# A change to a kernel

A Trainium2 kernel in raw Bass. Each change is traced through the code before it is run; then its result is given, and at the end why.

## The inputs

From the reference program:

~~~python
D_MODEL = 1024
BATCH = 1
SEQ = 256
DEPTH = 1
DEC_BATCH = 1
DEC_SEQ = 256
PAST_LEN = 128
N_MOD = 6
D_SGU = D_MODEL
CHUNK = 128
SGU_HEADS = D_SGU // 128
SGU_HEAD_DIM = D_SGU // SGU_HEADS
D_POOL = D_MODEL
POOL_WINDOWS = (2, 4, 8, 16)
POOL_GROUPS = len(POOL_WINDOWS)
POOL_GROUP_DIM = D_POOL // POOL_GROUPS
N_BRANCH = 2
D_IN = 2 * D_SGU + D_POOL + N_BRANCH * D_MODEL
N_GROUPS = 4
EXPERTS_PER_GROUP = 8
N_EXPERTS = N_GROUPS * EXPERTS_PER_GROUP
TOP_K = 2
D_EXPERT = D_MODEL // 2
EXPERT_BLOCK = 128
ALPHA = (2.0 * DEPTH) ** 0.25
BETA = (8.0 * DEPTH) ** -0.25
LN_EPS = 1e-5
kernel_name = "hybrid_sgu_pool_hmoe_encoder"
_drawn_inputs = setup_inputs
def setup_inputs(seed: int = 0) -> dict:
    key = jax.random.key(seed)
    ks = jax.random.split(key, 32)
    def nrm(k, shape, scale):
        return jax.random.normal(k, shape, jnp.float32) * scale
    L, D = DEPTH, D_MODEL
    return {
        "x_prompt": nrm(ks[0], (BATCH, SEQ, D), 1.0),
        "x_sample": nrm(ks[1], (DEC_BATCH, DEC_SEQ, D), 1.0),
        "c_prompt": nrm(ks[2], (BATCH, D), 1.0),
        "c_sample": nrm(ks[3], (DEC_BATCH, D), 1.0),
        "w_mod": nrm(ks[4], (L, D, N_MOD * D), 0.5 * D ** -0.5),
        "b_mod": nrm(ks[5], (L, N_MOD * D), 0.01),
        "w_in": nrm(ks[6], (L, D, D_IN), D ** -0.5),
        "b_in": nrm(ks[7], (L, D_IN), 0.01),
        "w_spatial": nrm(ks[8], (L, SGU_HEADS, CHUNK, CHUNK), CHUNK ** -0.5),
        "b_spatial": 1.0 + nrm(ks[9], (L, SGU_HEADS, CHUNK), 0.1),
        "sgu_g": 1.0 + nrm(ks[10], (L, D_SGU), 0.05),
        "sgu_b": nrm(ks[11], (L, D_SGU), 0.01),
        "w_pool": nrm(ks[12], (L, POOL_GROUPS, POOL_GROUP_DIM, POOL_GROUP_DIM), POOL_GROUP_DIM ** -0.5),
        "pool_scale": 1.0 + nrm(ks[13], (L, D_POOL), 0.05),
        "w_branch_a": nrm(ks[14], (L, D_SGU, D), D_SGU ** -0.5),
        "w_branch_b": nrm(ks[15], (L, D_POOL, D), D_POOL ** -0.5),
        "w_out": nrm(ks[16], (L, D, D), BETA * D ** -0.5),
        "ln1_g": 1.0 + nrm(ks[17], (L, D), 0.05),
        "ln1_b": nrm(ks[18], (L, D), 0.01),
        "w_router_group": nrm(ks[19], (L, D, N_GROUPS), D ** -0.5),
        "b_router_group": nrm(ks[20], (L, N_GROUPS), 0.01),
        "w_router_expert": nrm(ks[21], (L, D, N_EXPERTS), D ** -0.5),
        "b_router_expert": nrm(ks[22], (L, N_EXPERTS), 0.01),
        "w_exp_gate": nrm(ks[23], (L, N_EXPERTS, D, D_EXPERT), D ** -0.5),
        "w_exp_up": nrm(ks[24], (L, N_EXPERTS, D, D_EXPERT), D ** -0.5),
        "w_exp_down": nrm(ks[25], (L, N_EXPERTS, D_EXPERT, D), BETA * D_EXPERT ** -0.5),
        "ln2_g": 1.0 + nrm(ks[26], (L, D), 0.05),
        "ln2_b": nrm(ks[27], (L, D), 0.01),
    }
def setup_inputs(seed=0):
    import zlib
    import numpy as np
    out = dict(_drawn_inputs(seed))
    spreads = {}
    factors = {'b_mod': 8.0,
     'b_in': 8.0,
     'b_spatial': 8.0,
     'sgu_g': 22.994,
     'sgu_b': 64.0,
     'pool_scale': 8.0,
     'ln1_b': 5.219,
     'b_router_group': 57.491,
     'b_router_expert': 51.264,
     'ln2_b': 6.241}
    for name, (base, spread) in spreads.items():
        noise = np.random.default_rng([zlib.crc32(name.encode()), seed]).standard_normal(out[name].shape)
        drawn = base * np.exp(spread * noise) if base else spread * noise
        out[name] = __import__('jax').numpy.asarray(drawn.astype(out[name].dtype))
    for name, factor in factors.items():
        out[name] = (out[name] * factor).astype(out[name].dtype)
    return out
~~~

## The kernel

This version passes the check below. Parts that the changes do not touch are left out, as marked.

~~~python
import concourse.bass as bass
from concourse import mybir
from contextlib import ExitStack
D = 1024
REQ = 2
SEQ = 256
TOK = REQ * SEQ
KC = D // 128
TILES = TOK // 128
HALF = 64
D_IN = 5 * D
NEXP = 32
NGRP = 4
# ... lines 14 to 16 left out
CAP = 64
ASSIGN = 2 * TOK
FURTHER = ASSIGN // CAP
# ... lines 20 to 22 left out
ALPHA = 2.0 ** 0.25
EPS = 1e-5
# ... lines 25 to 31 stand in the diff
                   w_exp_gate, w_exp_up, w_exp_down, ln2_g, ln2_b, consts, y_prompt, y_sample):
# ... lines 33 to 38 stand in the diff
        base = (nc.sbuf_base + 63) // 64 * 64
        def at(name, shape, dt, off):
            return nc.alloc_sbuf_tensor_at(name, shape, dt, offset=base + off)
        def sem(name):
            return ctx.enter_context(nc.semaphore(name))
        K = 1024
        SLOT = 48 * K
        R0 = 3 * SLOT
        S0 = R0 + 16 * K
# ... lines 48 to 56 left out
        raw = at("raw", [128, 2, KC, 512], f32, SLOT)
        modraw0 = at("modraw0", [128, 4, 4, 512], f32, SLOT)
        m_b = at("m_b", [128, KC, TOK], f32, SLOT + 32 * K)
        modraw = at("modraw", [128, 2, 4, 512], f32, SLOT + 32 * K)
        h_hi = at("h_hi", [128, KC, TOK], f32r, 2 * SLOT)
# ... lines 62 to 67 stand in the diff
        n_t = at("n_t", [128, KC, TOK], f32, R0)
        wp_raw = at("wp_raw", [128, 4, 2, 256], f32, R0)
        bs_bc = at("bs_bc", [128, 8, 128], f32, R0 + 8 * K)
        res = at("res", [128, TILES, D], f32, R0)
        cst = at("cst", [128, C_END], f32, S0)
        pcol = at("pcol", [128, 64], f32, S0 + 2432)
        mod_t = at("mod_t", [128, 6, KC, REQ], f32, S0 + 2688)
        scale1p = at("scale1p", [128, KC, REQ], f32, S0 + 3072)
        silu_c = at("silu_c", [128, REQ, KC], f32, S0 + 3136)
        st = at("st", [128, TILES, 2, 6], f32, S0 + 3200)
        mv = at("mv", [128, TILES, 2], f32, S0 + 3392)
        mv2 = at("mv2", [128, TILES, 2], f32, S0 + 3552)
        rs = at("rs", [128, 8, TILES], f32, S0 + 3424)
        modrow = at("modrow", [128, 3, 512], f32, S0 + 3584)
# ... lines 82 to 96 left out
        d32 = [at(f"d32_{i}", [128, TOK], f32, T0 + 16896 + 2048 * i) for i in range(2)]
        d_hi = at("d_hi", [128, 2, TOK], f32r, T0 + 20992)
        d_lo = at("d_lo", [128, 2, TOK], f32r, T0 + 25088)
        g32 = [at(f"g32_{i}", [128, TOK], f32, T0 + 29184 + 2048 * i) for i in range(2)]
        ln1_bc = at("ln1_bc", [128, 2, D], f32, T0)
        h2 = at("h2", [128, TILES, D], f32, T0 + 8192)
        h2_t = [at(f"h2_t{i}", [128, KC, 128], f32, T0 + 24576 + 4096 * i) for i in range(2)]
        wr = at("wr", [128, KC, NGRP + NEXP], f32, T0 + 33280)
        Q0 = T0 + 34432
# ... lines 106 to 112 stand in the diff
        q = [at(f"q{i}", [128, TILES, EPG], f32, Q0 + 2784 + 128 * i) for i in range(7)]
        q1 = at("q1", [128, 16, TILES], f32, Q0 + 3680)
        prod = at("prod", [128, TILES, NEXP], f32, T0 + 1024)
# ... lines 116 to 118 left out
        before_m = at("before_m", [128, 2, 128], bf16, T0 + 512)
# ... lines 120 to 133 left out
        B = [ctx.enter_context(nc.psum_tensor(f"bank{i}", [128, 512], f32)) for i in range(8)]
        Z = B[0:2]
        TR = B[2:4]
        MX = B[4:6]
# ... lines 138 to 140 left out
        ident = cst[:, C_ID:C_ID + 128]
# ... lines 142 to 148 left out
        s_w = [sem(f"s_w{i}") for i in range(2)]
        s_bs = sem("s_bs")
# ... lines 151 to 156 stand in the diff
        s_zero = sem("s_zero")
        s_scat = sem("s_scat")
# ... lines 159 to 163 left out
        pe_blk = sem("pe_blk")
        pe_tr = sem("pe_tr")
# ... lines 166 to 169 left out
        pe_bc = sem("pe_bc")
# ... lines 171 to 174 left out
        act_z = sem("act_z")
        act_dhi = sem("act_dhi")
        act_wphi = sem("act_wphi")
        act_pt = sem("act_pt")
        act_phi = sem("act_phi")
# ... lines 180 to 185 stand in the diff
        dve_c = sem("dve_c")
        dve_pro = sem("dve_pro")
        dve_st = sem("dve_st")
        dve_n = sem("dve_n")
        dve_row = sem("dve_row")
        dve_row0 = sem("dve_row0")
        dve_col = sem("dve_col")
        dve_aff = sem("dve_aff")
        dve_hlo = sem("dve_hlo")
        dve_wlo = sem("dve_wlo")
        dve_z = sem("dve_z")
        dve_tr = sem("dve_tr")
# ... lines 198 to 204 left out
        dve_m = sem("dve_m")
        dve_mlo = sem("dve_mlo")
        dve_h2 = sem("dve_h2")
# ... lines 208 to 239 left out
            def did(self, ins):
                ins.then_inc(self.s, 1)
                self.n += 1
                return self.n
            def sync(self):
                self.e.wait_ge(self.s, self.n)
# ... lines 246 to 262 left out
        def _(sp):
# ... lines 264 to 293 left out
            def load_gate_up(e, s):
                if isinstance(e, int) and e == NEXP - 1:
                    for chunks, loaded in ((slice(0, KC // 2), e_half), (slice(KC // 2, KC), e_gu[s])):
                        sp.dma_start(gate_w[s][:, chunks, :], gate_src(w_exp_gate, e)[:, chunks, :]).then_inc(loaded, 16)
                        sp.dma_start(up_w[s][:, chunks, :], gate_src(w_exp_up, e)[:, chunks, :]).then_inc(loaded, 16)
                    return
                sp.dma_start(gate_w[s][:, :, :], gate_src(w_exp_gate, e)).then_inc(e_gu[s], 16)
                sp.dma_start(up_w[s][:, :, :], gate_src(w_exp_up, e)).then_inc(e_gu[s], 16)
            def load_down(e, s):
                sp.dma_start(down_w[s][:, :, :], gate_src(w_exp_down, e)).then_inc(e_dn[s], 16)
# ... lines 304 to 316 stand in the diff
                sp.dma_start(xrows[s][:, :], half_rows(off)).then_inc(e_x[s], 16)
            def offset(e):
# ... lines 319 to 332 left out
            def load_further_rows(e):
                more = sp.value_load(tab[0:1, 1, bass.ds(e, 1)], min_val=0, max_val=7)
                first = sp.value_load(tab[0:1, 2, bass.ds(e, 1)], min_val=0, max_val=FURTHER)
# ... lines 336 to 361 left out
        def _(pool):
# ... lines 363 to 382 left out
            for n in range(8):
# ... lines 384 to 399 left out
                for r in range(REQ):
                    edges.append((src[:, r, 8 - w // 2:8], C_EDGE + 16 * g, w // 2))
                    if w > 2:
                        first = 8 - w // 2 + SEQ - w // 2 + 1
# ... lines 404 to 407 left out
                part, c, width = edges[-1]
# ... lines 409 to 411 left out
            pool.dma_start(sgu_bc[:, 1, :], sgu_b[0, :].partition_broadcast(128)).then_inc(s_sgu, 16)
# ... lines 413 to 416 left out
            for k in range(LAST_ROW // 512):
                pool.wait_ge(pe_blk, 22 + 3 * k)
                pool.dma_start(round_y[512 * k:512 * k + 512, :].rearrange("(p r) (h n) -> p (r h) n", p=128, h=2), zeroes).then_inc(s_zero, 16)
            pool.wait_ge(s_zero, 16 * (LAST_ROW // 512))
            pool.wait_ge(dve_a, 8)
# ... lines 422 to 429 stand in the diff
                for i in range(TILES):
                    pool.indirect_dma_start(packed_x[0:ASSIGN, :], bass.IndirectOffsetOnAxis(pos[:, j, i:i + 1], 0),
                                            h2[:, i, :], None, bounds_check=ASSIGN - 1, oob_is_err=False).then_inc(s_scat, 16)
            pool.wait_ge(dve_rt, 3)
            def store(y, turn, done, rows):
                row = turn * CAP
                pool.dma_start(round_y[bass.ds(row, rows), 0:512], y[0:rows, :]).then_inc(done, 16)
                pool.dma_start(round_y[bass.ds(row, rows), 512:1024], y[64:64 + rows, :]).then_inc(done, 16)
            def expert(e, s):
                off = pool.value_load(tab[0:1, 0, bass.ds(e, 1)], min_val=0, max_val=ASSIGN)
                more = pool.value_load(tab[0:1, 1, bass.ds(e, 1)], min_val=0, max_val=7)
                first = pool.value_load(tab[0:1, 2, bass.ds(e, 1)], min_val=0, max_val=FURTHER)
# ... lines 442 to 494 left out
        def _(pe):
            def mm(out, lhsT, rhs, start=True, stop=True):
                return pe.matmul(out, lhsT, rhs, start=start, stop=stop, skip_group_check=True)
# ... lines 498 to 507 left out
            def mod_cols(g, j):
                for k in range(4):
                    c = 4 * j + k
                    x = mm(COLS[j][:, 2 * c:2 * c + 2], modrow[32 * j:32 * j + 2, g, 128 * k:128 * k + 128],
                           ident[32 * j:32 * j + 2, 32 * j:32 * j + 2])
                x.then_inc(pe_modcol, 1)
# ... lines 514 to 532 left out
            def block_at(b, i, mov_hi, mov_lo, freed, count, fresh=None):
                pe.wait_ge(act_whi, b + 1)
                pe.wait_ge(dve_wlo, b + 1)
                if freed is not None:
                    pe.wait_ge(freed, count)
                for kc in range(KC):
                    if fresh is not None and kc == KC - 1:
                        pe.wait_ge(fresh[0], KC)
                        pe.wait_ge(fresh[1], KC)
                    mm(Z[i][:, :], w_hi[i][:, kc, :], mov_lo[:, kc, :], start=(kc == 0), stop=False)
                    mm(Z[i][:, :], w_hi[i][:, kc, :], mov_hi[:, kc, :], start=False, stop=False)
                    x = mm(Z[i][:, :], w_lo[i][:, kc, :], mov_hi[:, kc, :], start=False, stop=(kc == KC - 1))
                x.then_inc(pe_blk, 1)
            def transposes(k, zs, trs):
                pe.wait_ge(act_z, zs)
                if trs is not None:
                    pe.wait_ge(dve_tr, trs)
                for c in range(TILES):
                    x = pe.transpose(TR[k][:, 128 * c:128 * c + 128], g32[k][:, 128 * c:128 * c + 128], ident)
                x.then_inc(pe_tr, 1)
# ... lines 553 to 583 left out
            for n in range(8):
# ... lines 585 to 591 left out
                if n == 0:
                    pe.wait_ge(dve_row, 1)
# ... lines 594 to 600 stand in the diff
            with pe.Fori(2, 4) as t:
                for k in range(2):
                    block_at(16 + 2 * t + k, k, h_hi, h_lo, act_z, 16 + 2 * t + k - 1)
# ... lines 604 to 624 left out
            for k in range(2):
                block_at(48 + k, k, a_hi, a_lo, act_z, 39 + k)
# ... lines 627 to 642 stand in the diff
                    g, j = ch_id // 4, ch_id % 4
# ... lines 644 to 652 stand in the diff
                for hb in range(2):
                    if i:
# ... lines 655 to 675 stand in the diff
            for back in range(1, TILES):
# ... lines 677 to 702 left out
            def expert(e, s, turn, last=False):
# ... lines 704 to 721 left out
                first = pe.value_load(tab[0:1, 2, bass.ds(e, 1)], min_val=0, max_val=16)
                def further_round(turns):
# ... lines 724 to 730 left out
                    down(hid_t_x, s, B[5], x_sem)
                with pe.If(more > 0):
# ... lines 733 to 737 left out
                    with pe.If(more > 1):
                        with pe.Fori(1, more) as r:
# ... lines 740 to 745 stand in the diff
                    x = mm(B[3][CAP * c:CAP * c + CAP, :], sel[0][:, i, :], h2[:, i, 512 * c:512 * c + 512],
# ... lines 747 to 765 left out
        def _(act):
            def copy(out, in_, scale=1.0):
                return act.activation(out, in_, ACT.Copy, scale=scale)
# ... lines 769 to 792 left out
            def run(seg, n, evac=None):
                b = 8 * seg + n
                if evac:
                    act.wait_ge(pe_blk, b + 1)
                    evac(n, n % 2, b)
                if b + 2 < NBLK:
                    split_hi(b + 2)
# ... lines 800 to 866 left out
            def ev_u(n, i, b):
                if n >= 2:
                    act.wait_ge(dve_a, n - 1)
                act.activation(g32[i][:, :], Z[i][:, :], ACT.Gelu_apprx_tanh, bias=pcol[:, n:n + 1]).then_inc(act_z, 1)
# ... lines 871 to 875 left out
            for n in range(8):
# ... lines 877 to 913 stand in the diff
                copy(x_first[:, 512 * c:512 * c + 512], B[3][CAP * c:CAP * c + CAP, :]).then_inc(act_sel, 1)
            act.wait_ge(dve_h2, TILES)
            copy(res[:, :, :], res[:, :, :], scale=ALPHA).then_inc(act_res, 1)
            def round_(sm, banks, sgb, ht, y, n, ones, stored, count):
# ... lines 918 to 920 left out
                copy(ht[:, :, :].rearrange("p f c -> p (f c)"), banks[2][:, 0:FC * CAP]).then_inc(sm["ht"], 1)
# ... lines 922 to 928 left out
            def expert(e, s, turn):
                round_(m_sem, (B[0], B[1], B[3]), sg, hid_t, yout[s], e, 0, y_st[s],
                       None if isinstance(turn, int) and turn == 0 else 32 * turn)
                more = act.value_load(tab[0:1, 1, bass.ds(e, 1)], min_val=0, max_val=7)
                first = act.value_load(tab[0:1, 2, bass.ds(e, 1)], min_val=0, max_val=FURTHER)
                with act.If(more > 0):
                    with act.Fori(0, more) as r:
                        turns = act.snap(first + r)
                        round_(x_sem, (B[4], B[5], B[7]), sg_x, hid_t_x, yout_x, turns, 1, x_st, 32 * turns + 16)
# ... lines 938 to 941 left out
                    expert(3 * t + k, k, t)
# ... lines 943 to 949 stand in the diff
                x = copy(y_second[i][:, :], y_second[i][:, :], scale=route_w[:, 1, i:i + 1])
                if i == 0:
                    x.then_inc(f_t, 1)
                else:
                    copy(y_first[i][:, :], y_first[i][:, :], scale=route_w[:, 0, i:i + 1]).then_inc(f_w, 1)
            root(0)
            for i in range(2):
                act.wait_ge(dve_nb, 1)
                act.activation(y_first[i][:, :], y_first[i][:, :], ACT.Identity, scale=rs[:, 2, i:i + 1],
                               bias=rs[:, 4, i:i + 1]).then_inc(act_f, 1)
# ... lines 960 to 966 left out
        def _(dve):
            ch = Chain(dve, dve_c)
            def link(ins):
                ch.did(ins)
                ch.sync()
            sq = [0]
            def rstd(first, w):
                c = slice(first, first + w)
                ch.sync()
                dve.tensor_scalar(rs[:, 0, c], mv[:, c, 1], EPS, None, ALU.add).then_inc(dve_st, 1)
                sq[0] += 1
                dve.wait_ge(act_sq, sq[0])
                link(dve.reciprocal(rs[:, 2, c], rs[:, 1, c]))
                link(dve.tensor_tensor(rs[:, 3, c], rs[:, 2, c], rs[:, 2, c], ALU.mult))
                link(dve.tensor_tensor(rs[:, 3, c], rs[:, 3, c], rs[:, 0, c], ALU.mult))
                link(dve.tensor_scalar(rs[:, 3, c], rs[:, 3, c], -0.5, 1.5, ALU.mult, ALU.add))
                link(dve.tensor_tensor(rs[:, 2, c], rs[:, 2, c], rs[:, 3, c], ALU.mult))
# ... lines 984 to 1009 left out
            def mod_cols(g, tiles):
                cols = mod_t[:, :, :, :].rearrange("p v k r -> p (v k r)")
                for j in range(tiles):
                    dve.wait_ge(pe_modcol, 4 * g + j + 1)
                    x = dve.tensor_copy(cols[:, 32 * g + 8 * j:32 * g + 8 * j + 8], COLS[j][:, 8 * j:8 * j + 8])
                x.then_inc(dve_col, 1)
            def split_lo(b):
                u = b // 4
                par = b % 2
                dve.wait_ge(act_whi, b + 1)
                dve.tensor_tensor(w_lo[par][:, :, :], raw[:, u % 2, :, 128 * (b % 4):128 * (b % 4) + 128],
                                  w_hi[par][:, :, :].bitcast(f32), ALU.subtract).then_inc(dve_wlo, 1)
# ... lines 1022 to 1094 left out
            for n in range(8):
# ... lines 1096 to 1105 left out
                if n == 3:
                    dve.wait_ge(dve_row, 2)
# ... lines 1108 to 1110 left out
                    x.then_inc(dve_row, 1)
                if n in (4, 5):
                    if n == 4:
# ... lines 1114 to 1121 stand in the diff
                if n == 7:
                    v_norm(0)
            for n in range(8):
                b = 24 + n
                split_lo(b + 1)
                dve.wait_ge(pe_blk, b + 1)
                dve.wait_ge(act_z, 16 + n + 1)
                dve.tensor_tensor(m_b[:, n, :], Z[n % 2][:, :], m_b[:, n, :], ALU.mult).then_inc(dve_z, 1)
# ... lines 1130 to 1135 left out
            for n in range(8):
# ... lines 1137 to 1146 left out
                dve.wait_ge(act_z, 24 + n + 1)
                dve.tensor_tensor(d32[n % 2][:, :], d32[n % 2][:, :], g32[n % 2][:, :], ALU.mult).then_inc(dve_a, 1)
            for n in range(8):
                split_lo(41 + n)
# ... lines 1151 to 1159 stand in the diff
                    dve.wait_ge(dve_mlo, n - 1)
# ... lines 1161 to 1194 stand in the diff
                                                       op0=ALU.subtract, op1=ALU.mult))
            def bias1(i, gained):
                row = res[:, i, :]
                dve.wait_ge(dve_c, gained)
                return ch.did(dve.scalar_tensor_tensor(out=row, in0=row, scalar=rs[:, 2, i:i + 1], in1=ln1_bc[:, 1, :],
                                                       op0=ALU.mult, op1=ALU.add))
            def variance2(i, biased):
                dve.wait_ge(dve_c, biased)
                for hb in range(2):
                    read = ch.did(dve.bn_stats(st[:, i, hb, :], res[:, i, 512 * hb:512 * hb + 512]))
                dve.wait_ge(dve_c, read)
                aggregated = ch.did(dve.bn_aggr(mv2[:, i, :], st[:, i, :, :].rearrange("p a b -> p (a b)")))
                dve.wait_ge(dve_c, aggregated)
# ... lines 1208 to 1253 stand in the diff
            def col(k, w):
                return q1[:, k, :].rearrange("p (i a) -> p i a", a=1).broadcast_to([128, TILES, w])
            def first_max(src, w, kmax, kidx, tmp, out):
                link(dve.tensor_reduce(q1[:, kmax, :], src, AX.X, ALU.max))
                link(dve.tensor_tensor(tmp, src, col(kmax, w), ALU.is_equal))
# ... lines 1259 to 1266 stand in the diff
            dve.tensor_tensor(q1[:, 6:10, :].rearrange("p g i -> p i g"), lgg, col(0, NGRP), ALU.subtract).then_inc(dve_st, 1)
            link(dve.tensor_tensor(seltmp[:, :, :, :], lg[:, :, NGRP:].rearrange("p i (g e) -> p i g e", g=NGRP),
# ... lines 1269 to 1273 left out
            dve.tensor_tensor(q1[:, 11, :], q1[:, 13, :], q1[:, 10, :], ALU.subtract).then_inc(dve_st, 1)
            for j, oh in enumerate((q[4], q[6])):
                for i in range(TILES):
                    ch.did(dve.tensor_tensor(
                        onehot[:, j, i, :].rearrange("p (g e) -> p g e", g=NGRP),
                        q[1][:, i, 0:NGRP].rearrange("p (g a) -> p g a", a=1).broadcast_to([128, NGRP, EPG]),
                        oh[:, i, :].rearrange("p (a e) -> p a e", a=1).broadcast_to([128, NGRP, EPG]), ALU.mult))
# ... lines 1281 to 1293 stand in the diff
                link(dve.tensor_reduce(q1[:, j, :], prod[:, :, :], AX.X, ALU.add))
                x = dve.tensor_copy(pos[:, j, :], q1[:, j, :])
# ... lines 1296 to 1302 left out
            dve.tensor_tensor(sel[0][:, :, :], sel[0][:, :, :], sel[1][:, :, :], ALU.add).then_inc(dve_sel, 1)
# ... lines 1304 to 1323 left out
            link(dve.tensor_tensor(rounds[:, 4, :], earlier, rounds[:, 3, :], ALU.subtract))
            link(dve.tensor_copy(tab[0:1, 3:5, 0:NEXP], rounds[0:1, 3:5, :]))
# ... lines 1326 to 1332 stand in the diff
                link(dve.tensor_reduce(q1[:, j, :], prod[:, :, :], AX.X, ALU.add))
                x = dve.tensor_copy(pos_y[:, j, :], q1[:, j, :])
# ... lines 1335 to 1339 left out
            dve.tensor_copy(x_t[0][:, :, :].rearrange("p k c -> p (k c)"), B[2][:, :]).then_inc(m_sem["xt"], 1)
# ... lines 1341 to 1344 left out
            def expert(e, s, last=False):
# ... lines 1346 to 1350 left out
                more = dve.value_load(tab[0:1, 1, bass.ds(e, 1)], min_val=0, max_val=7)
                first = dve.value_load(tab[0:1, 2, bass.ds(e, 1)], min_val=0, max_val=16)
                with dve.If(more > 0):
                    with dve.Fori(0, more) as r:
                        turns = dve.snap(first + r)
                        dve.wait_ge(x_sem["xtr"], turns + 2)
                        join_halves(x_t_x, B[6]).then_inc(x_sem["xt"], 1)
                        dve.wait_ge(x_sem["silu"], turns + 1)
                        dve.tensor_tensor(hid_x[:, :], B[4][CAP:128, :], sg_x[:, :], ALU.mult).then_inc(x_sem["hid"], 1)
            with dve.Fori(0, 10) as t:
                for k in range(3):
# ... lines 1362 to 1368 stand in the diff
                y = y_first[i]
                if i == 0:
# ... lines 1371 to 1375 left out
                for c, bank in enumerate((B[0], B[2])):
                    part = y[:, 512 * c:512 * c + 512]
# ... lines 1378 to 1396 left out
            def newton(c, behind):
                dve.wait_ge(dve_c, behind)
                link(dve.tensor_tensor(rs[:, 3, c], rs[:, 2, c], rs[:, 2, c], ALU.mult))
                return ch.did(dve.tensor_tensor(rs[:, 3, c], rs[:, 3, c], rs[:, 0, c], ALU.mult))
            def newton_end(c, behind):
                dve.wait_ge(dve_c, behind)
                link(dve.tensor_scalar(rs[:, 3, c], rs[:, 3, c], -0.5, 1.5, ALU.mult, ALU.add))
                link(dve.tensor_tensor(rs[:, 2, c], rs[:, 2, c], rs[:, 3, c], ALU.mult))
# ... lines 1405 to 1411 stand in the diff
            pair = slice(0, 2)
            variance(pair, seen)
            y2 = gated(2)
            inverted = reciprocal_root(pair, roots + 1)
# ... lines 1416 to 1428 left out
            inverted = reciprocal_root(pair, roots + 2)
# ... lines 1430 to 1476 left out
~~~

## The check

Each version is built for the chip and then run in the instruction-level simulator with its race detector on. The run must end, and the outputs must be finite and agree with the reference within bounds. A version can fail by a data race, a semaphore race, a deadlock, NaN or inf, wrong values, a read of memory that it has not written, or a refusal by the build. The simulator fills memory that was never written with NaN and refuses most reads of bytes that still belong to an earlier tile. The race detector takes semaphore waits and drains, with what follows from them, as order. Queue order serves between TensorE's matmuls and transposes, except in the row-tile case below; on another engine it does not order a compute instruction's write after an earlier compute instruction's read, whatever the distance. It also counts as data races, when nothing orders them, two engines on one PSUM bank and 32-partition quadrant, reads included; two matmuls from different row tiles of one tiling mode into one bank and quadrant; and two Pool instructions in which different Q7 cores both read or both write the same 16 partitions, the cores being counted from each operand's start partition. A wait on an engine's compute instruction covers its earlier compute instructions. Most reads of SBUF or PSUM bytes last written under another tensor's name are refused, padding included.

## Change 1, to the kernel above

~~~diff
--- before.py
+++ after.py
@@ -25,7 +25,7 @@
 BIG = -3.0e38
 C_ID, C_LT, C_ONE, C_SEL, C_EDGE, C_IOTA, C_END = 0, 128, 256, 384, 512, 576, 608
 SEG_V, SEG_P, SEG_GB, SEG_WB, SEG_U, SEG_GA, SEG_WA, SEG_WO = range(8)
-NBLK = 64
+NBLK = 56
 def hybrid_encoder(nc, x_prompt, x_sample, c_prompt, c_sample, w_mod, b_mod, w_in, b_in, w_spatial,
                    b_spatial, sgu_g, sgu_b, w_pool, pool_scale, w_branch_a, w_branch_b, w_out,
                    ln1_g, ln1_b, w_router_group, b_router_group, w_router_expert, b_router_expert,
@@ -33,6 +33,7 @@
     bf16, f32, f32r, i32, u32 = mybir.dt.bfloat16, mybir.dt.float32, mybir.dt.float32r, mybir.dt.int32, mybir.dt.uint32
     ALU, ACT, AX = mybir.AluOpType, mybir.ActivationFunctionType, mybir.AxisListType
     packed_x = nc.dram_tensor("packed_x", (ASSIGN + 8 * CAP, D), f32).ap()
+    mod_rows_d = nc.dram_tensor("mod_rows_d", (2, 2, REQ, 2, 512), f32).ap()
     round_y = nc.dram_tensor("round_y", (ROUNDS * CAP, D), f32).ap()
     ctx = ExitStack()
     with ctx:
@@ -62,6 +63,13 @@
         h_lo = at("h_lo", [128, KC, TOK], f32r, 2 * SLOT + 16 * K)
         w_hi = [at(f"w_hi{i}", [128, KC, 128], f32r, 2 * SLOT + 32 * K + i * 8 * K) for i in range(2)]
         w_lo = [at(f"w_lo{i}", [128, KC, 128], f32r, 2 * SLOT + 36 * K + i * 8 * K) for i in range(2)]
+        wo_hi = [[at(f"wo_hi{c}{j}", [128, 2, 512], f32r, o) for j, o in enumerate(places)] for c, places in enumerate((
+            [S0 + 9728 + 20992 + 4096 * j for j in range(3)] + [2 * SLOT + 32 * K], [32 * K + 4096 * j for j in range(4)]))]
+        wo_lo = [at(f"wo_lo{c}", [128, KC, 512], f32r, SLOT + 16 * K * c) for c in range(2)]
+        first_half = [at(f"first_half{i}", [128, 512], f32, SLOT + (32 + 2 * i) * K) for i in range(2)]
+        second_half = at("second_half", [128, 512], f32, SLOT + 36 * K)
+        gate1_bc, shift2_bc, scale2_bc = (at(n, [128, D], f32, 2 * SLOT + (36 + 4 * v) * K)
+                                          for v, n in enumerate(("gate1_bc", "shift2_bc", "scale2_bc")))
         ln2_bc = at("ln2_bc", [128, 2, D], f32, 2 * SLOT)
         y_first = [at(f"y_first{i}", [128, D], f32, 2 * SLOT + (8 + 4 * i) * K) for i in range(TILES)]
         y_second = [at(f"y_second{i}", [128, D], f32, 2 * SLOT + (24 + 4 * i) * K) for i in range(TILES)]
@@ -106,7 +114,6 @@
         br_bc = at("br_bc", [128, NGRP + NEXP], f32, Q0)
         lg = at("lg", [128, TILES, NGRP + NEXP], f32, Q0 + 160)
         onehot = at("onehot", [128, 2, TILES, NEXP], f32, Q0 + 736)
-        st8 = at("st8", [128, TILES, KC, 6], f32, Q0 + 736)
         both = at("both", [128, TILES + 1, NEXP], bf16, Q0 + 1760)
         place = at("place", [128, TILES, NEXP], f32, T0)
         seltmp = at("seltmp", [128, TILES, NGRP, EPG], f32, Q0 + 2272)
@@ -151,6 +158,9 @@
         s_wp = sem("s_wp")
         s_sgu = sem("s_sgu")
         s_xres = sem("s_xres")
+        s_rows = sem("s_rows")
+        s_gate1 = sem("s_gate1")
+        s_mod2 = sem("s_mod2")
         s_ln1 = sem("s_ln1")
         s_wr = sem("s_wr")
         s_ln2 = sem("s_ln2")
@@ -180,6 +190,14 @@
         act_ahi = sem("act_ahi")
         act_mhi = sem("act_mhi")
         act_sq = sem("act_sq")
+        act_wohi = sem("act_wohi")
+        act_half = sem("act_half")
+        act_alpha = sem("act_alpha")
+        dve_wolo = sem("dve_wolo")
+        dve_half = sem("dve_half")
+        pool_gated = sem("pool_gated")
+        pool_half = sem("pool_half")
+        pe_out = sem("pe_out")
         act_rt = sem("act_rt")
         act_res = sem("act_res")
         act_f = sem("act_f")
@@ -304,13 +322,15 @@
             def load_expert(e, s):
                 load_gate_up(e, s)
                 load_down(e, s)
-            sp.wait_ge(pe_blk, 56)
-            sp.wait_ge(dve_m, 8)
-            load_expert(0, 0)
-            sp.wait_ge(dve_wlo, NBLK)
-            load_expert(1, 1)
             sp.wait_ge(pe_blk, NBLK)
-            load_expert(2, 2)
+            load_gate_up(0, 0)
+            sp.wait_ge(pe_out, 2 * TILES)
+            load_down(0, 0)
+            load_gate_up(1, 1)
+            load_gate_up(2, 2)
+            sp.wait_ge(dve_h2, TILES)
+            load_down(1, 1)
+            load_down(2, 2)
             def half_rows(off):
                 return packed_x[bass.ds(off, CAP), :].rearrange("r (h n) -> (r h) n", h=2)
             def load_rows(s, off):
@@ -422,8 +442,26 @@
             for r, x in enumerate((x_prompt, x_sample)):
                 pool.dma_start(res[HALF * r:HALF * r + HALF, :, :],
                                x[0, :, :].rearrange("(i p) d -> p i d", p=HALF)).then_inc(s_xres, 16)
+            pool.wait_ge(dve_row, 3)
+            for j in range(4):
+                pool.dma_start(mod_rows_d[:, j // 2, :, j % 2, :].rearrange("g r n -> r g n"),
+                               modrow[32 * j:32 * j + 2, 1:3, :]).then_inc(s_rows, 16)
             pool.dma_start(ln1_bc[:, 0, :], ln1_g[0, :].partition_broadcast(128)).then_inc(s_ln1, 16)
             pool.dma_start(ln1_bc[:, 1, :], ln1_b[0, :].partition_broadcast(128)).then_inc(s_ln1, 16)
+            pool.wait_ge(s_rows, 64)
+            pool.wait_ge(pe_blk, NBLK)
+            for table, g, v, loaded in ((gate1_bc, 0, 0, s_gate1), (shift2_bc, 0, 1, s_mod2), (scale2_bc, 1, 0, s_mod2)):
+                for r in range(REQ):
+                    pool.dma_start(table[HALF * r:HALF * r + HALF, :],
+                                   mod_rows_d[g, v, r, :, :].rearrange("c n -> (c n)").partition_broadcast(HALF)).then_inc(loaded, 16)
+            pool.wait_ge(s_gate1, 32)
+            pool.wait_ge(act_alpha, 1)
+            for i in range(TILES):
+                part = first_half[i % 2][:, :]
+                pool.wait_ge(act_half, i + 1)
+                pool.tensor_tensor(part, part, gate1_bc[:, 0:512], ALU.mult).then_inc(pool_gated, 1)
+                pool.wait_ge(pool_gated, i + 1)
+                pool.tensor_tensor(res[:, i, 0:512], res[:, i, 0:512], part, ALU.add).then_inc(pool_half, 1)
             pool.wait_ge(dve_rt, 2)
             pool.wait_ge(dve_h2, TILES)
             for j in range(2):
@@ -594,7 +632,6 @@
                 mod_unit(modraw[:, n % 2, :, :], n)
             for k in range(2):
                 block_at(16 + k, k, h_hi, h_lo, act_z, 15 + k)
-                mod_cols(1, k)
             for k in range(2):
                 block_at(18 + k, k, h_hi, h_lo, act_z, 17 + k)
             pooled(3)
@@ -627,16 +664,29 @@
             with pe.Fori(0, 3) as t:
                 for k in range(2):
                     block_at(50 + 2 * t + k, k, a_hi, a_lo, dve_z, 8 + 2 * t + k + 1)
+            def out_half(i, c):
+                bank = B[2 * (i % 2) + c]
+                tokens = slice(128 * i, 128 * i + 128)
+                if i >= 2:
+                    pe.wait_ge((act_half, dve_half)[c], i - 1)
+                for kc in range(KC):
+                    if i == 0 and kc % 2 == 0:
+                        pe.wait_ge(act_wohi, 4 * c + kc // 2 + 1)
+                        pe.wait_ge(dve_wolo, 4 * c + kc // 2 + 1)
+                    if i == 0 and c == 0 and kc == KC - 1:
+                        pe.wait_ge(act_mhi, KC)
+                        pe.wait_ge(dve_mlo, KC)
+                    hi, lo = wo_hi[c][kc // 2][:, kc % 2, :], wo_lo[c][:, kc, :]
+                    mm(bank[:, :], h_hi[:, kc, tokens], lo, start=(kc == 0), stop=False)
+                    mm(bank[:, :], h_hi[:, kc, tokens], hi, start=False, stop=False)
+                    x = mm(bank[:, :], h_lo[:, kc, tokens], hi, start=False, stop=(kc == KC - 1))
+                x.then_inc(pe_out, 1)
+            pe.wait_ge(dve_z, 16)
             pe.wait_ge(act_mhi, KC - 1)
             pe.wait_ge(dve_mlo, KC - 1)
-            block_at(56, 0, h_hi, h_lo, dve_z, 15, fresh=(act_mhi, dve_mlo))
-            block_at(57, 1, h_hi, h_lo, dve_z, 16)
-            transposes(0, 41, 7)
-            with pe.Fori(1, 4) as t:
-                for k in range(2):
-                    block_at(56 + 2 * t + k, k, h_hi, h_lo, act_z, 39 + 2 * t + k)
-                    transposes(1 - k, 40 + 2 * t + k, 6 + 2 * t + k)
-            transposes(1, 48, 14)
+            for i in range(TILES):
+                for c in range(2):
+                    out_half(i, c)
             def broadcast(vec, banks):
                 for c in range(2):
                     ch_id = 2 * vec + c
@@ -644,9 +694,6 @@
                     x = mm(banks[c][:, :], cst[32 * j:32 * j + 2, C_SEL:C_SEL + 128], modrow[32 * j:32 * j + 2, g, :])
                 x.then_inc(pe_bc, 1)
             pe.wait_ge(dve_row, 3)
-            pe.wait_ge(dve_col, 2)
-            broadcast(4, (B[4], B[5]))
-            broadcast(3, (B[6], B[7]))
             pe.wait_ge(s_wr, 64)
             def h2_transposes(i):
                 pe.wait_ge(dve_h2, i + 1)
@@ -655,21 +702,20 @@
                         pe.wait_ge(act_rt, 2 * i - 1 + hb)
                     for k in range(4):
                         kc = 4 * hb + k
-                        x = pe.transpose(TR[hb][:, 128 * k:128 * k + 128], h2[:, i, 128 * kc:128 * kc + 128], ident)
+                        x = pe.transpose(MX[hb][:, 128 * k:128 * k + 128], h2[:, i, 128 * kc:128 * kc + 128], ident)
                     x.then_inc(pe_rt, 1)
-            pe.wait_ge(dve_tr, 16)
             for i in range(TILES):
                 h2_transposes(i)
                 for kc in range(KC):
                     if kc % 4 == 0:
                         pe.wait_ge(act_rt, 2 * i + kc // 4 + 1)
-                    x = mm(B[0][:, 64 * i:64 * i + NGRP + NEXP], h2_t[i % 2][:, kc, :], wr[:, kc, :], start=(kc == 0), stop=(kc == KC - 1))
+                    x = mm(B[6][:, 64 * i:64 * i + NGRP + NEXP], h2_t[i % 2][:, kc, :], wr[:, kc, :], start=(kc == 0), stop=(kc == KC - 1))
                 x.then_inc(pe_lg, 1)
             pe.wait_ge(dve_rt, 1)
             before, every = before_m[:, 0, :], before_m[:, 1, :]
             def count(first, last, lhsT, src, start=False, stop=False):
                 w = last - first + 1
-                return mm(B[1][:, NEXP * first:NEXP * (last + 1)], lhsT,
+                return mm(B[7][:, NEXP * first:NEXP * (last + 1)], lhsT,
                           both[:, src:src + w, :].rearrange("p i n -> p (i n)"), start=start, stop=stop)
             count(0, 4, every, 0, start=True)
             count(0, 3, before, 1)
@@ -740,6 +786,7 @@
                             pe.wait_ge(x_x, 16 * (others + r))
                             pe.sem_inc(pe_go, 1)
                             further_round(pe.snap(first + r))
+            pe.wait_ge(dve_half, TILES)
             pe.wait_ge(dve_sel, 1)
             for i in range(TILES):
                 for c in range(2):
@@ -877,37 +924,50 @@
                 run(SEG_GA, n, ev_ga)
                 if n == 0:
                     a_high(7)
+            def wo_high(c, j):
+                act.wait_ge(s_w[c], 16 * 8)
+                copy(wo_hi[c][j][:, :, :], raw[:, c, 2 * j:2 * j + 2, :]).then_inc(act_wohi, 1)
             for n in range(8):
                 run(SEG_WA, n)
                 act.wait_ge(dve_m, n + 1)
-                copy(h_hi[:, n, :], d32[n % 2][:, :]).then_inc(act_mhi, 1)
-            def ev_o(n, i, b):
-                act.wait_ge(pe_tr, 8 + n - 1)
-                for r in range(REQ):
-                    x = act.activation(g32[i][:, :].rearrange("p (i r n) -> p i r n", i=TILES, r=REQ)[:, :, r, :],
-                                       Z[i][:, SEQ * r:SEQ * r + SEQ].rearrange("p (i n) -> p i n", i=TILES), ACT.Copy,
-                                       scale=mod_t[:, 2, n, r:r + 1])
-                x.then_inc(act_z, 1)
-            act.wait_ge(dve_col, 2)
-            for n in range(8):
-                run(SEG_WO, n, ev_o)
-            act.wait_ge(dve_st, 3)
-            act.activation(rs[:, 1, :], rs[:, 0, :], ACT.Sqrt).then_inc(act_sq, 1)
+                copy(h_hi[:, n, :].rearrange("p (i r q) -> p r i q", i=TILES, r=REQ),
+                     d32[n % 2][:, :].rearrange("p (r i q) -> p r i q", i=TILES, r=REQ)).then_inc(act_mhi, 1)
+                if n == 2:
+                    act.wait_ge(s_xres, 32)
+                    copy(res[:, :, 0:512], res[:, :, 0:512], scale=ALPHA).then_inc(act_alpha, 1)
+                if 4 <= n < 7:
+                    wo_high(0, n - 4)
+                if n == 7:
+                    act.wait_ge(pe_blk, NBLK - 1)
+                    wo_high(0, 3)
+            for j in range(4):
+                wo_high(1, j)
+            def root1(i):
+                act.wait_ge(dve_st, 3 + 2 * i)
+                act.activation(rs[:, 1, i:i + 1], rs[:, 0, i:i + 1], ACT.Sqrt).then_inc(act_sq, 1)
+            def first_out(i):
+                act.wait_ge(pe_out, 2 * i + 1)
+                if i >= 2:
+                    act.wait_ge(pool_half, i - 1)
+                copy(first_half[i % 2][:, :], B[2 * (i % 2)][:, :]).then_inc(act_half, 1)
             def root2(i):
-                act.wait_ge(dve_st, 4 + i)
+                act.wait_ge(dve_st, 4 + 2 * i)
                 act.activation(rs[:, 6, i:i + 1], rs[:, 5, i:i + 1], ACT.Sqrt).then_inc(act_sq, 1)
-            root2(0)
+            first_out(0)
             for i in range(TILES):
+                root1(i)
                 if i + 1 < TILES:
-                    root2(i + 1)
+                    first_out(i + 1)
+                root2(i)
+            for i in range(TILES):
                 for hb in range(2):
                     act.wait_ge(pe_rt, 2 * i + hb + 1)
                     if i >= 2:
                         act.wait_ge(pe_lg, i - 1)
-                    copy(h2_t[i % 2][:, 4 * hb:4 * hb + 4, :], TR[hb][:, :].rearrange("p (k n) -> p k n", k=4)).then_inc(act_rt, 1)
-            act.wait_ge(dve_st, 8)
+                    copy(h2_t[i % 2][:, 4 * hb:4 * hb + 4, :], MX[hb][:, :].rearrange("p (k n) -> p k n", k=4)).then_inc(act_rt, 1)
+            act.wait_ge(dve_st, 11)
             act.activation(q1[:, 2:6, :].rearrange("p k i -> p (k i)"), q1[:, 6:10, :].rearrange("p k i -> p (k i)"), ACT.Exp).then_inc(act_rt, 1)
-            act.wait_ge(dve_st, 9)
+            act.wait_ge(dve_st, 12)
             act.activation(q1[:, 12, :], q1[:, 11, :], ACT.Exp).then_inc(act_rt, 1)
             act.wait_ge(pe_sel, 1)
             for c in range(2):
@@ -943,7 +1003,7 @@
             expert(30, 0, 10)
             expert(31, 1, 10)
             def root(k):
-                act.wait_ge(dve_st, 10 + k)
+                act.wait_ge(dve_st, 13 + k)
                 act.activation(rs[:, 1, 2 * k:2 * k + 2], rs[:, 0, 2 * k:2 * k + 2], ACT.Sqrt).then_inc(act_sq, 1)
             for i in range(TILES):
                 act.wait_ge(f_g[i], 32)
@@ -1114,8 +1174,6 @@
                         dve.wait_ge(dve_tr, 8)
                     stats(v_nat[:, 2 * n - 8, :], 2 * n - 8)
                     stats(v_nat[:, 2 * n - 7, :], 2 * n - 7)
-                if n == 5:
-                    mod_cols(1, 2)
                 if n == 6:
                     rstd(0, TILES)
                     dve.wait_ge(s_sgu, 32)
@@ -1151,9 +1209,16 @@
                 if n == 0:
                     a_low(7)
             dve.wait_ge(dve_alo, 8)
+            def wo_low(c, j):
+                dve.wait_ge(act_wohi, 4 * c + j + 1)
+                dve.tensor_tensor(wo_lo[c][:, 2 * j:2 * j + 2, :], raw[:, c, 2 * j:2 * j + 2, :],
+                                  wo_hi[c][j][:, :, :].bitcast(f32), ALU.subtract).then_inc(dve_wolo, 1)
+            def by_tile(row):
+                return row.rearrange("p (i r q) -> p r i q", i=TILES, r=REQ)
             for n in range(8):
                 b = 48 + n
-                split_lo(b + 1)
+                if b + 1 < NBLK:
+                    split_lo(b + 1)
                 dve.wait_ge(pe_blk, b + 1)
                 dve.wait_ge(act_z, 32 + n + 1)
                 if n >= 2:
@@ -1161,34 +1226,31 @@
                 dve.tensor_tensor(g_a[:, n, :], Z[n % 2][:, :], g_a[:, n, :], ALU.mult).then_inc(dve_z, 1)
                 dve.wait_ge(dve_z, 8 + n + 1)
                 dve.tensor_tensor(d32[n % 2][:, :], g_a[:, n, :], m_b[:, n, :], ALU.add).then_inc(dve_m, 1)
+                if n >= 5:
+                    wo_low(0, n - 5)
                 dve.wait_ge(act_mhi, n + 1)
-                dve.tensor_tensor(h_lo[:, n, :], d32[n % 2][:, :], h_hi[:, n, :].bitcast(f32), ALU.subtract).then_inc(dve_mlo, 1)
-            def block_stats(n):
-                dve.wait_ge(dve_tr, 8 + n + 1)
-                for i in range(TILES):
-                    ch.did(dve.bn_stats(st8[:, i, n, :], res[:, i, 128 * n:128 * n + 128]))
+                dve.tensor_tensor(by_tile(h_lo[:, n, :]), d32[n % 2][:, :].rearrange("p (r i q) -> p r i q", i=TILES, r=REQ),
+                                  by_tile(h_hi[:, n, :]).bitcast(f32), ALU.subtract).then_inc(dve_mlo, 1)
+            wo_low(0, 3)
+            for j in range(4):
+                wo_low(1, j)
             dve.wait_ge(s_xres, 32)
-            def residual(n):
-                dve.wait_ge(pe_tr, 8 + n + 1)
-                part = res[:, :, 128 * n:128 * n + 128]
-                dve.scalar_tensor_tensor(out=part, in0=part, scalar=ALPHA, in1=TR[n % 2][:, :].rearrange("p (c n) -> p c n", c=TILES),
-                                         op0=ALU.mult, op1=ALU.add).then_inc(dve_tr, 1)
-            for n in range(8):
-                if n < 7:
-                    split_lo(57 + n)
-                if n >= 2:
-                    block_stats(n - 2)
-                if n:
-                    residual(n - 1)
-            residual(7)
-            block_stats(6)
-            block_stats(KC - 1)
-            ch.sync()
-            for i in range(TILES):
-                ch.did(dve.bn_aggr(mv[:, i, :], st8[:, i, :, :].rearrange("p a b -> p (a b)")))
-            rstd(0, TILES)
-            ch.sync()
+            dve.wait_ge(s_gate1, 32)
             dve.wait_ge(s_ln1, 32)
+            def first_stats(i):
+                dve.wait_ge(pool_half, i + 1)
+                ch.did(dve.bn_stats(st[:, i, 0, :], res[:, i, 0:512]))
+            def second_out(i):
+                dve.wait_ge(pe_out, 2 * i + 2)
+                ch.did(dve.tensor_tensor(second_half[:, :], B[2 * (i % 2) + 1][:, :], gate1_bc[:, 512:1024], ALU.mult))
+                ch.sync()
+                part = res[:, i, 512:1024]
+                dve.scalar_tensor_tensor(out=part, in0=part, scalar=ALPHA, in1=second_half[:, :],
+                                         op0=ALU.mult, op1=ALU.add).then_inc(dve_half, 1)
+                dve.wait_ge(dve_half, i + 1)
+                link(dve.bn_stats(st[:, i, 1, :], part))
+                link(dve.bn_aggr(mv[:, i, :], st[:, i, :, :].rearrange("p a b -> p (a b)")))
+                dve.tensor_scalar(rs[:, 0, i:i + 1], mv[:, i, 1:2], EPS, None, ALU.add).then_inc(dve_st, 1)
             def gain1(i):
                 row = res[:, i, :]
                 return ch.did(dve.scalar_tensor_tensor(out=row, in0=row, scalar=mv[:, i, 0:1], in1=ln1_bc[:, 0, :],
@@ -1208,46 +1270,45 @@
                 dve.tensor_scalar(rs[:, 5, i:i + 1], mv2[:, i, 1:2], EPS, None, ALU.add).then_inc(dve_st, 1)
             def features(half):
                 return half.rearrange("t (p k) -> t p k", k=KC)
-            variance2(0, bias1(0, gain1(0)))
-            for i in range(TILES):
-                more = i + 1 < TILES
-                var, root, tmp, inv = (rs[:, k, i:i + 1] for k in (5, 6, 3, 7))
-                if more:
-                    gained = gain1(i + 1)
-                dve.wait_ge(act_sq, 4 + i)
-                inverted = ch.did(dve.reciprocal(inv, root))
-                if more:
-                    biased = bias1(i + 1, gained)
-                dve.wait_ge(dve_c, inverted)
+            def newton(inv, root, tmp, var, roots):
+                dve.wait_ge(act_sq, roots)
+                link(dve.reciprocal(inv, root))
                 link(dve.tensor_tensor(tmp, inv, inv, ALU.mult))
                 link(dve.tensor_tensor(tmp, tmp, var, ALU.mult))
-                corrected = ch.did(dve.tensor_scalar(tmp, tmp, -0.5, 1.5, ALU.mult, ALU.add))
-                if more:
-                    variance2(i + 1, biased)
-                dve.wait_ge(dve_c, corrected)
-                inverted = ch.did(dve.tensor_tensor(inv, inv, tmp, ALU.mult))
+                link(dve.tensor_scalar(tmp, tmp, -0.5, 1.5, ALU.mult, ALU.add))
+                return ch.did(dve.tensor_tensor(inv, inv, tmp, ALU.mult))
+            for i in range(TILES):
+                first_stats(i)
+                second_out(i)
+                gained = gain1(i)
+                inverted = newton(*(rs[:, k, i:i + 1] for k in (2, 1, 3, 0)), roots=3 + 2 * i)
+                dve.wait_ge(dve_c, inverted)
+                variance2(i, bias1(i, gained))
                 if i == 0:
-                    dve.wait_ge(pe_bc, 2)
-                halves = [slice(512 * c, 512 * c + 512) for c in range(2)]
+                    dve.wait_ge(s_mod2, 64)
+                by_chunk = h2[:, i, :].rearrange("t (k p) -> t p k", k=KC)
                 scaled = []
-                by_chunk = h2[:, i, :].rearrange("t (k p) -> t p k", k=KC)
-                for c, part in enumerate(halves):
+                for c in range(2):
+                    part = slice(512 * c, 512 * c + 512)
                     scaled.append(ch.did(dve.scalar_tensor_tensor(out=by_chunk[:, 64 * c:64 * c + 64, :], in0=features(res[:, i, part]),
-                                                                  scalar=mv2[:, i, 0:1], in1=features(B[4 + c][:, :]),
+                                                                  scalar=mv2[:, i, 0:1], in1=features(scale2_bc[:, part]),
                                                                   op0=ALU.subtract, op1=ALU.mult)))
+                inv = rs[:, 7, i:i + 1]
+                inverted = newton(inv, *(rs[:, k, i:i + 1] for k in (6, 3, 5)), roots=4 + 2 * i)
                 dve.wait_ge(dve_c, inverted)
                 for c in range(2):
-                    dve.wait_ge(dve_c, scaled[c])
                     part = by_chunk[:, 64 * c:64 * c + 64, :]
-                    x = dve.scalar_tensor_tensor(out=part, in0=part, scalar=inv, in1=features(B[6 + c][:, :]),
+                    x = dve.scalar_tensor_tensor(out=part, in0=part, scalar=inv, in1=features(shift2_bc[:, 512 * c:512 * c + 512]),
                                                  op0=ALU.mult, op1=ALU.add)
                 x.then_inc(dve_h2, 1)
             ch.sync()
             ch.did(dve.tensor_copy(slots[:, 0:NEXP], cst[:, C_IOTA:C_IOTA + NEXP]))
             ch.did(dve.tensor_scalar(slots[:, NEXP:CAP], cst[:, C_IOTA:C_IOTA + NEXP], float(NEXP), None, ALU.add))
+            ch.did(dve.memset(both[:, 0, :], 0.0))
+            ch.did(dve.tensor_copy(before_m[:, :, :].rearrange("p a n -> p (a n)"), cst[:, C_LT:C_LT + 256]))
             dve.wait_ge(pe_lg, TILES)
             NL = NGRP + NEXP
-            link(dve.tensor_tensor(lg[:, :, :], B[0][:, 0:256].rearrange("p (i n) -> p i n", i=TILES)[:, :, 0:NL],
+            link(dve.tensor_tensor(lg[:, :, :], B[6][:, 0:256].rearrange("p (i n) -> p i n", i=TILES)[:, :, 0:NL],
                                    br_bc[:, :].rearrange("p (a n) -> p a n", a=1).broadcast_to([128, TILES, NL]), ALU.add))
             def iota(w):
                 return cst[:, C_IOTA:C_IOTA + w].rearrange("p (a n) -> p a n", a=1).broadcast_to([128, TILES, w])
@@ -1259,8 +1320,6 @@
                 link(dve.scalar_tensor_tensor(out=tmp, in0=tmp, scalar=-64.0, in1=iota(w), op0=ALU.mult, op1=ALU.add))
                 link(dve.tensor_reduce(q1[:, kidx, :], tmp, AX.X, ALU.min))
                 link(dve.tensor_tensor(out, tmp, col(kidx, w), ALU.is_equal))
-            link(dve.memset(both[:, 0, :], 0.0))
-            link(dve.tensor_copy(before_m[:, :, :].rearrange("p a n -> p (a n)"), cst[:, C_LT:C_LT + 256]))
             lgg = lg[:, :, 0:NGRP]
             oh_g = q[1][:, :, 0:NGRP]
             first_max(lgg, NGRP, 0, 1, q[0][:, :, 0:NGRP], oh_g)
@@ -1281,13 +1340,13 @@
             ch.sync()
             dve.tensor_tensor(both[:, 1:, :], onehot[:, 0, :, :], onehot[:, 1, :, :], ALU.add).then_inc(dve_rt, 1)
             dve.wait_ge(pe_lg, TILES + 1)
-            totals = B[1][:, NEXP * TILES:NEXP * TILES + NEXP]
+            totals = B[7][:, NEXP * TILES:NEXP * TILES + NEXP]
             cum, start = seltmp[:, 0, :, :].rearrange("p a b -> p (a b)"), seltmp[:, 1, :, :].rearrange("p a b -> p (a b)")
             cnt = seltmp[:, 2, :, :].rearrange("p a b -> p (a b)")
             link(dve.tensor_copy(cnt, totals))
             link(dve.tensor_tensor_scan(cum, ones[:, 0:NEXP], cnt, 0.0, ALU.mult, ALU.add))
             link(dve.tensor_tensor(start, cum, cnt, ALU.subtract))
-            link(dve.tensor_tensor(place[:, :, :], B[1][:, 0:NEXP * TILES].rearrange("p (i n) -> p i n", i=TILES),
+            link(dve.tensor_tensor(place[:, :, :], B[7][:, 0:NEXP * TILES].rearrange("p (i n) -> p i n", i=TILES),
                                    start.rearrange("p (a n) -> p a n", a=1).broadcast_to([128, TILES, NEXP]), ALU.add))
             for j in range(2):
                 link(dve.tensor_tensor(prod[:, :, :], onehot[:, j, :, :], place[:, :, :], ALU.mult))
@@ -1326,7 +1385,7 @@
             link(dve.tensor_scalar(few[:, :], cnt[0:1, :], CAP / 2, None, ALU.is_le))
             link(dve.tensor_tensor(earlier, earlier, cst[:, C_IOTA:C_IOTA + NEXP], ALU.add))
             link(dve.tensor_scalar(earlier, earlier, float(CAP), None, ALU.mult))
-            link(dve.tensor_tensor(place[:, :, :], B[1][:, 0:NEXP * TILES].rearrange("p (i n) -> p i n", i=TILES),
+            link(dve.tensor_tensor(place[:, :, :], B[7][:, 0:NEXP * TILES].rearrange("p (i n) -> p i n", i=TILES),
                                    earlier.rearrange("p (a n) -> p a n", a=1).broadcast_to([128, TILES, NEXP]), ALU.add))
             for j in range(2):
                 link(dve.tensor_tensor(prod[:, :, :], onehot[:, j, :, :], place[:, :, :], ALU.mult))
@@ -1362,7 +1421,7 @@
                     expert(3 * t + k, k)
             expert(30, 0)
             expert(31, 1, last=True)
-            dve.wait_ge(pe_bc, 3)
+            dve.wait_ge(pe_bc, 1)
             dve.wait_ge(s_ln2, 32)
             dve.wait_ge(act_res, 1)
             def gated(i):
@@ -1405,7 +1464,7 @@
             def gain(i):
                 dve.wait_ge(act_f, i + 1)
                 dve.tensor_tensor(y_first[i][:, :], y_first[i][:, :], ln2_bc[:, 0, :], ALU.mult).then_inc(f_m, 1)
-            roots = sq[0] + TILES
+            roots = sq[0] + 2 * TILES
             ch.sync()
             for i in range(2):
                 seen = aggregate(i, statistics(i, with_residual(i, gated(i))))
~~~

### Trace

1. Hunks, in order.
- `NBLK` 64 to 56; DRAM `mod_rows_d`; SBUF views `wo_hi`, `wo_lo`, `first_half`, `second_half`, `gate1_bc`, `shift2_bc`, `scale2_bc`; `st8` dropped.
- Eleven new semaphores.
- SP: expert loads re-gated on `pe_blk`, `pe_out`, `dve_h2`.
- Pool: `modrow` goes to DRAM and back as three tables; Pool gates the first halves of `res`.
- PE: `mod_cols(1, k)`, blocks 56 to 63, their transposes and two broadcasts go; `out_half` uses B0 to B3; the router moves to B4 to B7; a `dve_half` wait is added.
- ACT: permuted `h_hi`, ALPHA copy, `wo_high`, `first_out`, `root1`; `dve_st` constants rise.
- DVE: `wo_low`, per-tile LN1 and LN2, B6/B7 reads, `pe_bc` 1, `roots`.

2. `wo_hi` addresses. `modrow` ends at S0+3584+6144 = S0+9728, the base of the first three places, consistent with T0. They cover T0+20992..33280, over `d_hi`, `d_lo` and both `g32`, ending where `wr` starts. Does an old reader remain? ACT writes them at n = 4, 5, 6 of SEG_WA after `dve_m` 5, 6, 7. Each follows `pe_blk` 53 or more, so the pooled matmuls, old transposes and DVE's SEG_U reads of `g32` are done.
The fourth place is `w_hi[0]`, exactly 4096 bytes. Its last reader is block 54; `act.wait_ge(pe_blk, NBLK - 1)` is 55, which covers it.

3. `wo_hi[1]` lies at 32K..48K of slot 0, written after ACT passed `dve_m` 8 and `pe_blk` 55. A tenant read by block 55 would be covered too, since `dve_m` 8 follows DVE's wait for `pe_blk` 56. The tenants' lines are left out. Formerly slot 0 was released by `pe_blk` 56 and `dve_m` 8. If the upper third is `g_a`, its last read is the add that raises `dve_m` to 8, and the new order covers it. Printed lines show no conflict.

4. `wo_lo` over `raw`. `s_w[c]` must reach 128: w_out is units 14 and 15, the eighth use of each raw half. The loading loop is left out. Can the loads start? Half 1 needs block 55's splits: ACT issues `split_hi(55)` at n = 5, DVE `split_lo(55)` at n = 6, both before the `wo_high(1, j)` calls. `wo_low` waits for `act_wohi` 4c+j+1, so ACT has read those rows, then subtracts in place, with matching fp32-sized elements.

5. SEG_WA cycle check. DVE n = 5 waits `act_wohi` 1, raised by ACT at n = 4 after `dve_m` 5. DVE n = 7 waits 3, raised at ACT n = 6 after `dve_m` 7. PE block 55 needs `dve_z` 14, from n = 5, and `act_whi` 56 from ACT n = 5. None needs output work. The ALPHA copy at n = 2 waits `s_xres`, whose DMAs precede Pool's wait on `pe_blk` 56; the zeroing waits start at 22. No cycle.

6. Permutation. `h_hi` gets column 128i+64r+q from token 256r+64i+q. `res` puts request r, row 64i+q, at partition 64r+q of tile i. They agree, and `h_lo` uses the same map. Its DVE operands have three free dimensions; the Trainium skill, under the DVE state page, names three 3-D patterns for tensor_tensor, and step/count pairs describe only the free side. The existing `seltmp` instruction has the same rank.

7. Modulation tables. Chunk 2v+c sits in group ch//4, row 32(ch%4). Gate1 is chunks 4, 5: DRAM [0,0]. Shift2 is 6, 7: [0,1]. Scale2 is 8, 9: [1,0]. The loop names those. All four j write both groups, and `s_rows` 64 orders the read-back. The old broadcast multiplied straight by vector 4, so the table's value needs no added one. Tables land in `w_lo[0]`, `w_hi[1]`, `w_lo[1]` after `pe_blk` 56, the last reader. Two gate DMAs make 32; four others make 64.

8. PE banks. `dve_z` 16 frees B0/B1; earlier B2/B3 reads precede the same DVE position or ACT's `act_mhi`. For tile 2, c = 0 waits `act_half` 1 and c = 1 `dve_half` 1; tile 3 waits 2 each. `dve_half` rises on the instruction consuming `second_half`, after `ch.sync()` covered the PSUM read. Every accumulation owns its whole bank, opening with `start=(kc == 0)`. Weight waits run `act_wohi`/`dve_wolo` 1..4 then 5..8; `h` chunk 7 has its own wait for 8.

9. First-half path. ACT copies tile i after `pe_out` 2i+1; from i = 2 it waits `pool_half` i-1, when tile i-2's buffer has been read. Pool waits `act_half`, multiplies in SBUF, waits `pool_gated`, adds into `res`, already scaled under `act_alpha`. No PSUM operand; all start at partition 0. `first_half` and `second_half` overlay `m_b`; `pe_out` follows `act_mhi` 8, which follows `dve_m` 8.

10. Does the LN pipeline stall? DVE tile 0: `pool_half` 1, `pe_out` 2, raises `dve_st` 3; ACT `root1(0)` gives `act_sq` 3; `first_out(1)` needs `pe_out` 3 only; `root2(0)` waits `dve_st` 4. Tile 2's `first_out` needs `pe_out` 5 and `pool_half` 1, so nothing later. Tile 3 ends with `dve_st` 10 and `act_sq` 10. Then 11, 12, 13+k follow, and `roots` = 2+8 = 10, since the old code waited on 4 after three square roots and one was removed.

11. Same-engine DVE hazards. `second_half` is overwritten after `dve_half` of the previous tile was waited. `first_stats` is covered by `ch.sync()` before `gain1`. `st[:, i]` is rewritten by `variance2` after its linked aggregate. Newton's tuple order (2,1,3,0) is inverse, root, temporary, variance; the second call adds 6, 3, 5. Waiting for `inverted` also covers the smaller `scaled` counts. The later redefinition of `newton` follows these calls.

12. Overlays after `out_half`. `h2[3]`, T0+20480..24576, overlaps `wo_hi[0][0]`; its write follows `pe_out` 8. `h2_t` also overlaps it; ACT writes after `pe_rt`, and the Trainium skill says matmuls complete in program order. `before_m` over `ln1_bc` follows `ch.sync()`, so the last `bias1` has finished.

13. Expert loads. Gate/up 0 go after `pe_blk` 56; down 0, over `wo_hi[1]`, after `pe_out` 8. Slots 1 and 2 gate/up replace `raw`/`wo_lo` and `h` after that. Down 1 and 2 replace the halves and tables after `dve_h2` 4, which follows all Pool and DVE reads.

14. Router banks. B6 logits are read before selection. B7 is read again for `pos_y`; the further round writes B7 only for `ht`, past a DVE `hid` product later in DVE's program. B3 gets `dve_half` 4 before the row selection. Only the gate2 broadcast remains, so `pe_bc` 1 fits.

15. Remaining risk: the hidden raw-load count and slot 0 tenants. The riskiest visible access is `wo_high(0, 3)` over `w_hi[0]`, closed by `act.wait_ge(pe_blk, NBLK - 1)`. No printed line leads to a failure, so the forecast is a pass.

Verdict before the run: it passes the check (chance of passing: 77 in 100).

### Result

The version passed the check.

## Why change 1 passed

A near version failed with a data race:

~~~text
RaceCondition: Single-core race (core 0)
WRITE(h2_135) without proper synchronization with prior op READ(wo_hi03_77) which is PE instruction #1726, but this WRITE is only synchronized with PE instructions through #1657.
Prior Instruction I-3928 :  PE Matmult out=[dt.float32@bank0_set:[[512, 128], [1, 512]]] in=[dt.float32r@wo_hi03_77_set:[[1024, 128], [1, 512]], dt.float32r@h_lo_69_set+3328:[[4096, 128], [1, 128]]] start_tensor_calc=False stop_tensor_calc=False tile_size=(128, 128) tile_position=(0, 0) 
[cut]
~~~

From that version to this one:

~~~diff
--- before.py
+++ after.py
@@ -65,9 +65,9 @@
         w_lo = [at(f"w_lo{i}", [128, KC, 128], f32r, 2 * SLOT + 36 * K + i * 8 * K) for i in range(2)]
         wo_hi = [[at(f"wo_hi{c}{j}", [128, 2, 512], f32r, o) for j, o in enumerate(places)] for c, places in enumerate((
-            [S0 + 9728 + 20992 + 4096 * j for j in range(3)] + [S0 + 9728 + 8192], [32 * K + 4096 * j for j in range(4)]))]
+            [S0 + 9728 + 20992 + 4096 * j for j in range(3)] + [2 * SLOT + 32 * K], [32 * K + 4096 * j for j in range(4)]))]
         wo_lo = [at(f"wo_lo{c}", [128, KC, 512], f32r, SLOT + 16 * K * c) for c in range(2)]
         first_half = [at(f"first_half{i}", [128, 512], f32, SLOT + (32 + 2 * i) * K) for i in range(2)]
         second_half = at("second_half", [128, 512], f32, SLOT + 36 * K)
-        gate1_bc, shift2_bc, scale2_bc = (at(n, [128, D], f32, 2 * SLOT + (32 + 4 * v) * K)
+        gate1_bc, shift2_bc, scale2_bc = (at(n, [128, D], f32, 2 * SLOT + (36 + 4 * v) * K)
                                           for v, n in enumerate(("gate1_bc", "shift2_bc", "scale2_bc")))
         ln2_bc = at("ln2_bc", [128, 2, D], f32, 2 * SLOT)
@@ -936,6 +936,9 @@
                     act.wait_ge(s_xres, 32)
                     copy(res[:, :, 0:512], res[:, :, 0:512], scale=ALPHA).then_inc(act_alpha, 1)
-                if n >= 4:
+                if 4 <= n < 7:
                     wo_high(0, n - 4)
+                if n == 7:
+                    act.wait_ge(pe_blk, NBLK - 1)
+                    wo_high(0, 3)
             for j in range(4):
                 wo_high(1, j)
~~~

The weakest place is the home of `wo_hi[0][3]`. Every output tile's `out_half(i, 0)` reads it for kc 6 and 7, up to tile 3, while DVE already writes `h2` for tile 0.

The near version put it at `S0 + 9728 + 8192`, which is T0+8192, exactly tile 0 of `h2`. That tile's first write is ordered only behind `pe_out` 2. The message names the pair: 24 matmuls per `out_half` put #1726, counted from the synced #1657, at tile 2, c = 0, kc 6, third matmul. Its `h_lo` offset 3328 = 6·512 + 256 and its bank 0 agree.

Here the fourth place is `2 * SLOT + 32 * K`, the 4096 bytes of `w_hi[0]`, and the tables start at 36K, above it. Block 54 reads `w_hi[0]` last; `act.wait_ge(pe_blk, NBLK - 1)` waits for 55 completions before `wo_high(0, 3)` writes. The first three places overlap `h2` only in tile 3 (T0+20480 to 24576), written after `pe_out` 8.

The rule, from the check and the message: a write needs order, by semaphore waits and drains with what follows from them, after every earlier reader on another engine.

On a chip. No chip run of this version is shown, and a pass in the simulator leaves that open.

The trace in hindsight. Step 2 decided it, with step 12: the fourth place is `w_hi[0]`, freed by the wait for 55, and tile 3 of `h2` follows `pe_out` 8. Step 12 does not say that tiles 0 to 2 of `h2` end at T0+20480, below the first place at T0+20992. Steps 3, 4 and 13 rest on left-out lines (slot 0 tenants, the raw loads, the expert buffers' addresses), and step 5's zeroing count on the left-out `LAST_ROW`. The pass settles those doubts for the check only.

To carry over. When weights reread by every output tile are placed over scratch, compare their bytes with what another engine writes for the first tile, and check that this write waits for the last tile's read, as well as that the old tenant has been released.
